# A change to a kernel

A Trainium2 kernel in Tile for eight cores. Each change is traced through the code before it is run; then its result is given, and at the end why.

## The inputs

From the reference program:

~~~python
D_MODEL = 1024
BATCH = 1
SEQ = 4096
DEPTH = 1
CHUNK = 64
Q_BLOCK = 128
FOX_HEADS = 8
FOX_HEAD_DIM = 64
FOX_WIDTH = FOX_HEADS * FOX_HEAD_DIM
RET_HEADS = 4
RET_HEAD_DIM = 128
RET_WIDTH = RET_HEADS * RET_HEAD_DIM
D_MIX = FOX_WIDTH + RET_WIDTH
SPLIT_SIZES = [FOX_WIDTH, FOX_WIDTH, FOX_WIDTH, FOX_WIDTH, FOX_HEADS, RET_WIDTH, RET_WIDTH, RET_WIDTH, RET_WIDTH]
D_IN = sum(SPLIT_SIZES)
ROPE_BASE = 10000.0
NORM_EPS = 1e-6
GN_EPS = 1e-5
kernel_name = "hybrid_fox_retention_block"
_drawn_inputs = setup_float32
def setup_float32(seed: int = 0) -> dict:
    key = jax.random.key(0)
    kx, kg1, kin, kfb, kout, kg2 = jax.random.split(key, 6)
    x = jax.random.normal(kx, (BATCH, SEQ, D_MODEL), jnp.float32)
    pre_norm_gain = 1.0 + 0.02 * jax.random.normal(kg1, (DEPTH, D_MODEL), jnp.float32)
    w_in = jax.random.normal(kin, (DEPTH, D_MODEL, D_IN), jnp.float32) * (D_MODEL ** -0.5)
    fox_forget_bias = jnp.linspace(1.0, 6.0, FOX_HEADS, dtype=jnp.float32)[None, :] + 0.01 * jax.random.normal(kfb, (DEPTH, FOX_HEADS), jnp.float32)
    w_out = jax.random.normal(kout, (DEPTH, D_MIX, D_MODEL), jnp.float32) * (D_MIX ** -0.5)
    post_norm_gain = 1.0 + 0.02 * jax.random.normal(kg2, (DEPTH, D_MODEL), jnp.float32)
    return {"x": x, "pre_norm_gain": pre_norm_gain, "w_in": w_in, "fox_forget_bias": fox_forget_bias, "w_out": w_out, "post_norm_gain": post_norm_gain}
def setup_float32(seed=0):
    import zlib
    import numpy as np
    out = dict(_drawn_inputs(seed))
    spreads = {}
    factors = {}
    for name, (base, spread) in spreads.items():
        noise = np.random.default_rng([zlib.crc32(name.encode()), seed]).standard_normal(out[name].shape)
        drawn = base * np.exp(spread * noise) if base else spread * noise
        out[name] = __import__('jax').numpy.asarray(drawn.astype(out[name].dtype))
    for name, factor in factors.items():
        out[name] = (out[name] * factor).astype(out[name].dtype)
    return out
def setup_inputs():
    return {k: jnp.asarray(v).astype(jnp.bfloat16) for k, v in setup_float32(0).items()}
~~~

## The kernel

This version passes the check below.

~~~python
import numpy as np
import ml_dtypes
import concourse.bass as bass
import concourse.tile as tile
from concourse import mybir
from concourse.libnrt import (
    PhysicalAddress,
    crosses_d2d,
    get_dma_mask_from_physical,
    logical_to_physical_core_id,
)
from concourse.kernels.custom_comms.mesh import (
    tile_mesh_allgather_device,
    tile_mesh_alltoall_device,
)
BF = mybir.dt.bfloat16
F32 = mybir.dt.float32
ACT = mybir.ActivationFunctionType
ALU = mybir.AluOpType
AX = mybir.AxisListType
GROUPS = [list(range(8))]
NP_BF = ml_dtypes.bfloat16
AXES = ("core_a", "core_b", "hbm")
VW = 68
def input_shard_spec():
    return {"x": (None, AXES, None)}
def _tables():
    lg = np.log1p(-np.exp(np.linspace(np.log(1.0 / 32), np.log(1.0 / 512), 4)))
    inv = 1.0 / (10000.0 ** (np.arange(64) / 64.0))
    ang = np.arange(4096)[:, None] * inv[None, :]
    cos, sin = np.cos(ang), np.sin(ang)
    rope = np.stack([cos, -sin, sin], 1).reshape(8, 4, 128, 3, 64).transpose(0, 2, 1, 3, 4)
    rope = np.ascontiguousarray(rope.reshape(8, 128, 768)).astype(NP_BF)
    i = np.arange(128)
    sc = 128.0 ** -0.5
    dec = np.zeros((128, 4, 4, 128))
    for h in range(4):
        for d in range(4):
            m = np.exp(lg[h] * np.abs(128 * d + i[None, :] - i[:, None]))
            if d == 0:
                m = m * ((i[:, None] // 64) <= (i[None, :] // 64))
            dec[:, h, d, :] = m * sc
    dec = dec.reshape(128, 2048).astype(NP_BF)
    loc = np.arange(512)
    qdec = np.exp(lg[:, None] * (loc[None, :] + 1.0))
    qdec = np.broadcast_to(qdec.reshape(1, 2048), (128, 2048)).astype(NP_BF)
    kdec = np.exp(lg[None, None, :] * (511.0 - (np.arange(4)[None, :, None] * 128 + i[:, None, None]))) * sc
    kdec = kdec.reshape(128, 16).astype(np.float32)
    wst = np.zeros((8, 8, 4))
    for r in range(8):
        for s in range(r):
            wst[r, s] = np.exp(lg * 512.0 * (r - 1 - s))
    wst = np.broadcast_to(wst.reshape(8, 1, 32), (8, 128, 32)).astype(np.float32)
    tri = (i[:, None] <= i[None, :]).astype(NP_BF)
    ident = np.eye(128).astype(NP_BF)
    neg = np.where(i[:, None] > i[None, :], -1e30, 0.0).astype(NP_BF)
    ones = np.ones((128, 128)).astype(NP_BF)
    blk = np.zeros((128, 2))
    blk[:64, 0] = 1
    blk[64:, 1] = 1
    cst = np.concatenate([tri, ident, neg, ones, blk.astype(NP_BF)], axis=1)
    return rope, dec, np.ascontiguousarray(qdec), kdec, np.ascontiguousarray(wst), cst
def kernel(tc, ins, outs):
    nc = tc.nc
    out = outs[0]
    rope_np, dec_np, qdec_np, kdec_np, wst_np, cst_np = _tables()
    rope_d = nc.inline_tensor(rope_np, name="ropetab")
    dec_d = nc.inline_tensor(dec_np, name="dectab")
    qdec_d = nc.inline_tensor(qdec_np, name="qdectab")
    kdec_d = nc.inline_tensor(kdec_np, name="kdectab")
    wst_d = nc.inline_tensor(wst_np, name="wsttab")
    cst_d = nc.inline_tensor(cst_np, name="csttab")
    x = ins["x"][0]
    w_in = ins["w_in"][0].rearrange("(k p) c -> p k c", p=128)
    w_out = ins["w_out"][0].rearrange("(k p) c -> p k c", p=128)
    pid = nc.sync.partition_id()
    from contextlib import ExitStack
    with ExitStack() as es:
        cp = es.enter_context(tc.sbuf_pool(name="const", bufs=1))
        wk = es.enter_context(tc.sbuf_pool(name="work", bufs=2))
        pp = es.enter_context(tc.sbuf_pool(name="pt", bufs=3))
        ps_s = es.enter_context(tc.psum_pool(name="ps_s", bufs=2))
        ps_a = es.enter_context(tc.psum_pool(name="ps_a", bufs=1))
        ps_g = es.enter_context(tc.psum_pool(name="ps_g", bufs=2))
        def T(name, shape, dt=BF, tag="", bufs=None):
            return cp.tile(shape, dt, name=name, tag=tag or name, bufs=bufs)
        xin = T("xin", [128, 4, 1024])
        cst = T("cst", [128, 514])
        g1b = T("g1b", [128, 1024])
        nc.scalar.dma_start(out=cst[:, 0:256], in_=cst_d[:, 0:256])
        for t in range(4):
            nc.sync.dma_start(out=xin[:, t, :], in_=x[t * 128:(t + 1) * 128, :])
        nc.scalar.dma_start(out=g1b[:], in_=ins["pre_norm_gain"][0:1, :].broadcast_to([128, 1024]))
        nc.scalar.dma_start(out=cst[:, 256:514], in_=cst_d[:, 256:514])
        tri, ident, neg, ones = cst[:, 0:128], cst[:, 128:256], cst[:, 256:384], cst[:, 384:512]
        def wload(name, c0, n, eng):
            t = T(name, [128, 8, n], tag="w" if n == 512 else "", bufs=4 if n == 512 else None)
            for k in ((0, 4), (4, 8)) if name == "wfv" else ((0, 8),):
                eng.dma_start(out=t[:, k[0]:k[1]], in_=w_in[:, k[0]:k[1], c0:c0 + n])
            return t
        wfv = wload("wfv", 1024, 512, nc.sync)
        wff = wload("wff", 2048, 8, nc.gpsimd)
        fbb = T("fbb", [128, 8])
        nc.gpsimd.dma_start(out=fbb[:], in_=ins["fox_forget_bias"][0:1, :].broadcast_to([128, 8]))
        wfk = wload("wfk", 512, 512, nc.sync)
        wfq = wload("wfq", 0, 512, nc.sync)
        wrk = wload("wrk", 2568, 512, nc.sync)
        rope = T("rope", [128, 4, 3, 64])
        nc.sync.dma_start(out=rope[:], in_=rope_d[bass.ds(pid, 1)].rearrange("o p (t c d) -> p (o t) c d", t=4, c=3))
        kdec = T("kdec", [128, 4, 4], F32)
        nc.sync.dma_start(out=kdec[:], in_=kdec_d[:, :].rearrange("p (t h) -> p t h", t=4))
        wst = T("wst", [128, 8, 4], F32)
        nc.sync.dma_start(out=wst[:], in_=wst_d[bass.ds(pid, 1)].rearrange("o p (r h) -> p (o r) h", r=8))
        wrv = wload("wrv", 3080, 512, nc.sync)
        wrq = wload("wrq", 2056, 512, nc.sync)
        dq = T("dq", [128, 8, 512])
        dec, qdec = dq[:, 0:4], dq[:, 4:8]
        nc.sync.dma_start(out=dec, in_=dec_d[:, :].rearrange("p (h c) -> p h c", h=4))
        nc.sync.dma_start(out=qdec, in_=qdec_d[:, :].rearrange("p (h c) -> p h c", h=4))
        wrz = wload("wrz", 3592, 512, nc.sync)
        wfz = wload("wfz", 1536, 512, nc.sync)
        wo = T("wo", [128, 8, 1024])
        nc.sync.dma_start(out=wo[:], in_=w_out)
        g2b = T("g2b", [128, 1024])
        nc.sync.dma_start(out=g2b[:], in_=ins["post_norm_gain"][0:1, :].broadcast_to([128, 1024]))
        mhalf = T("mhalf", [128, 16], F32)
        nc.vector.memset(mhalf[:], -0.5)
        def rsqrt(o, i, n):
            nc.gpsimd.tensor_tensor(out=o, in0=i, in1=mhalf[:, 0:n], op=ALU.pow)
        ENG = mybir.EngineType
        I32 = mybir.dt.int32
        LIMIT = 60.0
        from collections import deque
        from itertools import chain
        es.enter_context(tc.manual_schedule(engines={ENG.PE, ENG.Activation, ENG.DVE, ENG.Pool}))
        xT = T("xT", [128, 8, 512])
        KT = T("KT", [128, 8, 512])
        QT = T("QT", [128, 8, 512])
        nc.gpsimd.memset(QT[64:128].rearrange("p r c -> p (r c)").bitcast(F32), 0.0)
        v_send = T("v_send", [128, 8, 4, VW], tag="vsz")
        one32 = T("one32", [128, 32], F32)
        nc.vector.memset(one32[:], 1.0)
        pf = ps_a.tile([128, 4, 8], F32, name="acc0")
        warm = T("warm", [128, 1], F32)
        nc.scalar.activation(warm[:], one32[:, 0:1], ACT.Square)
        ring = {"wide": True, "n": 0}
        def gtile(shape, dt=F32):
            ring["n"] += 1
            if ring["wide"] == "s" or ring["wide"] and ring["n"] % 2:
                return ps_s.tile(shape, dt, name="st")
            return ps_g.tile(shape, dt, name="g")
        def proj_mm(p, w, t, ks=range(8)):
            for k in ks:
                nc.tensor.matmul(p[:], lhsT=xT[:, k, t * 128:(t + 1) * 128], rhs=w[:, k, :], start=(k == 0), stop=(k == 7))
        def proj_nat(w, t):
            p = gtile([128, 512], F32)
            proj_mm(p, w, t)
            return p
        def norm_stat(t):
            ssq = wk.tile([128, 1], F32, name="ssq", bufs=4)
            if t != 1:
                sq = wk.tile([128, 1024], BF, name="y")
                nc.scalar.activation(sq[:], xin[:, t, :], ACT.Square, accum_out=ssq[:])
            else:
                sqv = wk.tile([128, 1024], BF, name="y")
                nc.vector.scalar_tensor_tensor(out=sqv[:], in0=xin[:, t, :], scalar=1.0, in1=xin[:, t, :], op0=ALU.mult, op1=ALU.mult, accum_out=ssq[:])
            return ssq
        def norm_rstd(ssq):
            ms = wk.tile([128, 1], F32, name="ms", bufs=4)
            nc.vector.tensor_scalar(ms[:], ssq[:], 1.0 / 1024, 1e-6, op0=ALU.mult, op1=ALU.add)
            rstd = wk.tile([128, 1], F32, name="rstd", bufs=4)
            rsqrt(rstd[:], ms[:], 1)
            return rstd
        def norm_scale(t, rstd):
            xs = wk.tile([128, 1024], BF, name="xs")
            nc.vector.scalar_tensor_tensor(out=xs[:], in0=xin[:, t, :], scalar=rstd[:], in1=g1b[:], op0=ALU.mult, op1=ALU.mult)
            return xs
        def norm_tr(t, xs):
            pt = gtile([128, 8, 128], BF)
            for k in range(8):
                nc.tensor.transpose(pt[:, k, :], xs[:, k * 128:(k + 1) * 128], ident)
            nc.scalar.copy(out=xT[:, :, t * 128:(t + 1) * 128], in_=pt[:])
        def v_tile(t):
            for k in range(8):
                nc.tensor.matmul(pf[:, t, :], lhsT=xT[:, k, t * 128:(t + 1) * 128], rhs=wff[:, k, :], start=(k == 0), stop=(k == 7), skip_group_check=True)
            p = proj_nat(wfv, t)
            nc.vector.tensor_copy(out=v_send[:, :, t, 0:64], in_=p[:].rearrange("p (h d) -> p h d", h=8))
        sqs = [norm_stat(t) for t in (0, 1, 2, 3)]
        rstds = [norm_rstd(q) for q in sqs[:2]]
        xs0 = norm_scale(0, rstds[0])
        xs1 = norm_scale(1, rstds[1])
        rstds += [norm_rstd(q) for q in sqs[2:]]
        norm_tr(0, xs0)
        norm_tr(1, xs1)
        xs2 = norm_scale(2, rstds[2])
        v_tile(0)
        norm_tr(2, xs2)
        xs3 = norm_scale(3, rstds[3])
        norm_tr(3, xs3)
        nc.gpsimd.memset(v_send[:, :, :, 64:VW], 2.0)
        nc.gpsimd.memset(KT[64:128].rearrange("p r c -> p (r c)").bitcast(F32), 0.0)
        nc.gpsimd.memset(KT[64:66, :, :], 1.0)
        for t in range(1, 4):
            v_tile(t)
        fl = T("fl", [128, 4, 8], F32)
        nc.vector.tensor_tensor(out=fl[:], in0=pf[:], in1=fbb[:].unsqueeze(1).broadcast_to([128, 4, 8]), op=ALU.add)
        fa = T("fa", [128, 32], F32)
        flf = fl[:].rearrange("p t h -> p (t h)")
        nc.scalar.activation(fa[:], flf, ACT.Abs)
        fe = T("fe", [128, 32], F32)
        nc.scalar.activation(fe[:], fa[:], ACT.Exp, scale=-1.0)
        fln = T("fln", [128, 32], F32)
        nc.scalar.activation(fln[:], fe[:], ACT.Ln, bias=1.0)
        logf = T("logf", [128, 4, 8], F32)
        nc.vector.scalar_tensor_tensor(out=logf[:].rearrange("p t h -> p (t h)"), in0=flf, scalar=0.0, in1=fln[:], op0=ALU.min, op1=ALU.subtract)
        lf_th = logf[:].rearrange("p t h -> p h t")
        nc.vector.tensor_copy(out=v_send[:, :, :, 65], in_=lf_th)
        nc.vector.tensor_tensor(out=v_send[:, :, :, 66], in0=lf_th, in1=v_send[:, :, :, 65], op=ALU.subtract)
        Vr = T("Vr", [128, 32, VW])
        tile_mesh_alltoall_device(tc, Vr[:].rearrange("p (r t) c -> p r (t c)", r=8), v_send[:].rearrange("p r t c -> p r (t c)"), replica_groups=GROUPS)
        for which, w in ((1, wfk), (0, wfq)):
            qk_send = T(f"qk_send{which}", [64, 8, 512], tag="big", bufs=2)
            for m in range(4):
                p = gtile([128, 512], F32)
                for k in range(8):
                    nc.tensor.matmul(p[:], lhsT=w[:, k, m * 128:(m + 1) * 128], rhs=xT[:, k, :], start=(k == 0), stop=(k == 7))
                sc = 1.0 if which else 0.125
                nc.scalar.activation(qk_send[:, 2 * m, :], p[0:64, :], ACT.Copy, scale=sc)
                nc.vector.tensor_scalar(qk_send[:, 2 * m + 1, :], p[64:128, :], sc, None, op0=ALU.mult)
            tile_mesh_alltoall_device(tc, (KT if which else QT)[0:64], qk_send[:], replica_groups=GROUPS)
        qT = T("qT", [128, 4, 512])
        kT = T("kT", [128, 4, 512])
        kd = T("kd", [128, 4, 512], tag="kdz")
        rv = T("rv", [128, 4, 512])
        def rope_in(p):
            pb = wk.tile([128, 4, 2, 64], BF, name="pb", tag="on")
            nc.scalar.copy(out=pb[:].rearrange("p h c d -> p (h c d)"), in_=p[:])
            return pb
        def rope_mul(which, t, pb):
            a = wk.tile([128, 4, 2, 64], BF, name="rota")
            bb = wk.tile([128, 4, 2, 64], BF, name="rotb")
            nc.vector.tensor_tensor(out=a[:].rearrange("p h c d -> p (h c) d"), in0=pb[:].rearrange("p h c d -> p (h c) d"), in1=rope[:, t, 0:1, :].broadcast_to([128, 8, 64]), op=ALU.mult)
            for c in range(2):
                nc.vector.tensor_tensor(out=bb[:, :, c, :], in0=pb[:, :, 1 - c, :], in1=rope[:, t, 1 + c:2 + c, :].broadcast_to([128, 4, 64]), op=ALU.mult)
            rot = wk.tile([128, 512], BF, name="rot")
            nc.vector.tensor_tensor(out=rot[:], in0=a[:].rearrange("p h c d -> p (h c d)"), in1=bb[:].rearrange("p h c d -> p (h c d)"), op=ALU.add)
            if which:
                for h in range(4):
                    nc.vector.tensor_scalar(kd[:, t, h * 128:(h + 1) * 128], rot[:, h * 128:(h + 1) * 128], kdec[:, t, h:h + 1], None, op0=ALU.mult)
            return rot
        def ret_tr(which, t, rot, eng):
            pt = gtile([128, 4, 128], BF)
            for h in range(4):
                nc.tensor.transpose(pt[:, h, :], rot[:, h * 128:(h + 1) * 128], ident)
            dst = (kT if which else qT)[:, :, t * 128:(t + 1) * 128]
            if eng == "act":
                nc.scalar.copy(out=dst, in_=pt[:])
            else:
                nc.vector.tensor_copy(out=dst, in_=pt[:])
        pn = ps_a.tile([128, 3, 32], F32, name="acc0")
        hl = T("hl", [128, 2, 32])
        rows = T("rows", [64, 128])
        negc = T("negc", [128, 32], F32)
        cg = T("cg", [128, 32], F32)
        def c_mm():
            pc = gtile([128, 2, 32], F32)
            for a, m in ((0, tri), (1, ones)):
                for c in (65, 66):
                    nc.tensor.matmul(pc[:, a, :], lhsT=m, rhs=Vr[:, :, c], start=(c == 65), stop=(c == 66), skip_group_check=True)
            cc = T("cc", [128, 2, 32], F32)
            nc.vector.tensor_copy(out=cc[:], in_=pc[:])
            incl = T("incl", [128, 32], F32)
            nc.vector.tensor_tensor_scan(out=incl[:], data0=one32[:], data1=cc[:, 1, :], initial=0.0, op0=ALU.mult, op1=ALU.add)
            nc.vector.tensor_tensor(out=cg[:], in0=incl[:], in1=cc[:, 1, :], op=ALU.subtract)
            nc.vector.tensor_tensor(out=cg[:], in0=cg[:], in1=cc[:, 0, :], op=ALU.add)
            nc.vector.tensor_scalar(negc[:], cg[:], -1.0, None, op0=ALU.mult)
        def qk_prod(r):
            prod = wk.tile([64, 2, 512], BF, name="xs")
            nc.vector.tensor_tensor(out=prod[:], in0=QT[0:64, r:r + 2, :], in1=KT[0:64, r:r + 2, :], op=ALU.mult)
            return prod
        def qk_norm_mm(col, r, prod):
            for i in range(8):
                nc.tensor.matmul(pn[:, col, 4 * r + i:4 * r + i + 1], lhsT=prod[:, i // 4, (i % 4) * 128:(i % 4 + 1) * 128], rhs=ones[0:64, 0:1], start=True, stop=True, skip_group_check=True)
        def r_rows():
            rr = T("rr", [128, 32], F32)
            nc.vector.tensor_tensor(out=rr[:], in0=cg[:], in1=pn[:, 0, :], op=ALU.subtract)
            nc.vector.tensor_copy(out=hl[:, 0, :], in_=rr[:])
            nc.vector.tensor_tensor(out=hl[:, 1, :], in0=rr[:], in1=hl[:, 0, :], op=ALU.subtract)
        def r_put(dst):
            pr = gtile([64, 128], BF)
            nc.tensor.transpose(pr[:], hl[:].rearrange("p a j -> p (a j)"), ident)
            nc.vector.tensor_copy(out=rows[:], in_=pr[:])
            for a in range(2):
                nc.sync.dma_start(
                    out=dst[64 + a:65 + a].rearrange("o r (t i) -> o (r t) i", t=4),
                    in_=rows[32 * a:32 * a + 32, :])
        e_all = T("e_all", [128, 8, 512], tag="w", bufs=4)
        def sq_piece(i):
            src = (KT if i < 4 else QT)[0:64, 2 * (i % 4):2 * (i % 4) + 2, :]
            t = wk.tile([64, 2, 512], BF, name="sqp", tag="y")
            nc.scalar.activation(t[:], src, ACT.Square)
            return t
        def sq_mm(i, t):
            qk_norm_mm(2 if i < 4 else 1, 2 * (i % 4), t)
        prev = None
        sqt = {}
        for t in range(4):
            p = proj_nat(wrk, t)
            if t == 3:
                sq_mm(1, sqt.pop(1))
            rot = rope_mul(1, t, rope_in(p))
            if t > 1:
                sqt[2 * t - 4] = sq_piece(2 * t - 4)
            if prev is not None:
                ret_tr(1, t - 1, prev, "dve")
            prev = rot
            p = proj_nat(wrv, t)
            if t > 1:
                sq_mm(2 * t - 4, sqt.pop(2 * t - 4))
            nc.scalar.copy(out=rv[:, t, :], in_=p[:])
            if t > 1:
                sqt[2 * t - 3] = sq_piece(2 * t - 3)
        pe = ps_a.tile([128, 4, 128], F32, name="acc1")
        def e_mm():
            for h in range(4):
                for t in range(4):
                    nc.tensor.matmul(pe[:, h, :], lhsT=kd[:, t, h * 128:(h + 1) * 128], rhs=rv[:, t, h * 128:(h + 1) * 128], start=(t == 0), stop=(t == 3), skip_group_check=True)
            e_send = T("e_send", [128, 512])
            nc.scalar.copy(out=e_send[:], in_=pe[:].rearrange("p h d -> p (h d)"))
            tile_mesh_allgather_device(tc, e_all[:], e_send[:], "R p f -> S p R f", replica_groups=GROUPS)
        p = proj_nat(wrq, 0)
        sq_mm(3, sqt.pop(3))
        ret_tr(1, 3, prev, "act")
        e_mm()
        rot = rope_mul(0, 0, rope_in(p))
        sqt[4], sqt[5] = sq_piece(4), sq_piece(5)
        c_mm()
        pr0 = qk_prod(0)
        pr2 = qk_prod(2)
        p = proj_nat(wrq, 1)
        ret_tr(0, 0, rot, "act")
        pb1 = rope_in(p)
        p = proj_nat(wrq, 2)
        sq_mm(4, sqt.pop(4))
        sq_mm(5, sqt.pop(5))
        sqt[6], sqt[7] = sq_piece(6), sq_piece(7)
        qk_norm_mm(0, 0, pr0)
        qk_norm_mm(0, 2, pr2)
        pr4 = qk_prod(4)
        pr6 = qk_prod(6)
        pb2 = rope_in(p)
        rot = rope_mul(0, 1, pb1)
        p = proj_nat(wrq, 3)
        qk_norm_mm(0, 4, pr4)
        qk_norm_mm(0, 6, pr6)
        sq_mm(6, sqt.pop(6))
        sq_mm(7, sqt.pop(7))
        ret_tr(0, 1, rot, "act")
        r_rows()
        nm = T("nm", [128, 2])
        nc.vector.tensor_reduce(out=nm[:], in_=pn[:, 1:3, :], op=ALU.max, axis=AX.X)
        pb3 = rope_in(p)
        p_r0 = ps_g.tile([128, 512], F32, name="g")
        ring["wide"] = "s"
        proj_mm(p_r0, wrz, 0, range(0, 4))
        r_put(QT)
        pm = gtile([1, 2, 128], F32)
        for c in range(2):
            nc.tensor.matmul(pm[:, c, :], lhsT=nm[:, c:c + 1], rhs=ident, start=True, stop=True, skip_group_check=True)
        mm = T("mm", [1, 4], F32)
        nc.vector.tensor_reduce(out=mm[:, 0:2], in_=pm[:], op=ALU.max, axis=AX.X)
        nc.vector.tensor_tensor(out=mm[:, 2:3], in0=mm[:, 0:1], in1=mm[:, 1:2], op=ALU.mult)
        unsafe = T("unsafe", [1, 1], I32)
        nc.vector.tensor_scalar(unsafe[:], mm[:, 2:3], (0.5 * LIMIT) ** 2, None, op0=ALU.is_gt)
        proj_mm(p_r0, wrz, 0, range(4, 8))
        def true_max():
            nc.vector.tensor_copy(out=hl[:, 0, :], in_=negc[:])
            nc.vector.tensor_tensor(out=hl[:, 1, :], in0=negc[:], in1=hl[:, 0, :], op=ALU.subtract)
            r_put(KT)
            nc.vector.memset(QT[64:66], 1.0)
            rr = T("rrm", [128, 32], F32)
            qf, kf = QT[:].rearrange("p r c -> p (r c)"), KT[:].rearrange("p r c -> p (r c)")
            with tc.For_i(0, 8) as r:
                m4 = wk.tile([128, 4], F32, name="m4", bufs=1)
                for t in range(4):
                    n = (t + 1) * 128
                    p = gtile([128, 512], F32)
                    nc.tensor.matmul(p[:, 0:n], lhsT=qf[:, bass.ds(r * 512 + t * 128, 128)], rhs=kf[:, bass.ds(r * 512, n)], start=True, stop=False, skip_group_check=True)
                    nc.tensor.matmul(p[:, n - 128:n], lhsT=neg, rhs=ident, start=False, stop=True, skip_group_check=True)
                    nc.vector.tensor_reduce(out=m4[:, t:t + 1], in_=p[:, 0:n], op=ALU.max, axis=AX.X)
                with tc.For_i(0, r) as rk:
                    x4 = wk.tile([128, 4], F32, name="x4", bufs=1)
                    for t in range(4):
                        p = gtile([128, 512], F32)
                        nc.tensor.matmul(p[:], lhsT=qf[:, bass.ds(r * 512 + t * 128, 128)], rhs=kf[:, bass.ds(rk * 512, 512)], start=True, stop=True)
                        nc.vector.tensor_reduce(out=x4[:, t:t + 1], in_=p[:], op=ALU.max, axis=AX.X)
                    nc.vector.tensor_tensor(out=m4[:], in0=m4[:], in1=x4[:], op=ALU.max)
                nc.vector.tensor_copy(out=rr[:, bass.ds(r * 4, 4)], in_=m4[:])
            nc.vector.tensor_scalar(rr[:], rr[:], -1.0, None, op0=ALU.mult)
            nc.vector.tensor_copy(out=hl[:, 0, :], in_=rr[:])
            nc.vector.tensor_tensor(out=hl[:, 1, :], in0=rr[:], in1=hl[:, 0, :], op=ALU.subtract)
            r_put(QT)
            nc.vector.memset(KT[64:66], 1.0)
        o_recvs = [None] * 4
        def units(b):
            us, room = [], [0, 0]
            for j in range(32):
                rj, tj = divmod(j, 4)
                rm = rj if tj <= b else rj + 1
                if rm > 7:
                    continue
                if rm < 4:
                    us.append([(j, rm, 0)])
                    continue
                n = 8 - rm
                bank = next((k for k in range(2) if room[k] >= n), None)
                if bank is None:
                    us.append([])
                    room, bank = [4, 4], 0
                c0 = 4 * bank + 4 - room[bank]
                us[-1].append((j, rm, c0 - rm))
                room[bank] -= n
            return us
        accs = {}
        def av(b, unit, P):
            if b not in accs:
                accs[b] = [ps_a.tile([128, 4, 65], F32, name=f"acc{i}") for i in range(2)]
            for j, rm, sh in unit:
                for r in range(rm, 8):
                    c0 = (r + sh) * 128
                    nc.tensor.matmul(accs[b][r // 4][:, r % 4, :], lhsT=P[:, c0:c0 + 128], rhs=Vr[:, j, 0:65], start=(j == 0 and r % 4 == 0), stop=(j == 4 * r + b), skip_group_check=True)
        def qk(b, unit):
            st = ps_s.tile([128, 1024], F32, name="st")
            P = pp.tile([128, 1024], BF, name="P")
            for j, rm, sh in unit:
                rj, tj = divmod(j, 4)
                lhs = KT[:, rj, tj * 128:(tj + 1) * 128]
                for hf in range(2):
                    r0, r1 = max(rm, 4 * hf), 4 * hf + 4
                    if r0 >= r1:
                        continue
                    diag = tj == b and r0 <= rj < r1
                    nc.tensor.matmul(st[:, (r0 + sh) * 128:(r1 + sh) * 128], lhsT=lhs, rhs=QT[:, r0:r1, b * 128:(b + 1) * 128], start=True, stop=not diag, skip_group_check=True)
                    if diag:
                        nc.tensor.matmul(st[:, (rj + sh) * 128:(rj + sh + 1) * 128], lhsT=ident, rhs=neg, start=False, stop=True, skip_group_check=True)
            for j, rm, sh in unit:
                c0, c1 = (rm + sh) * 128, (8 + sh) * 128
                nc.scalar.activation(P[:, c0:c1], st[:, c0:c1], ACT.Exp, bias=negc[:, j:j + 1])
            return P
        def o_done(b):
            o_send = wk.tile([128, 8, 64], BF, name="o_send")
            for hf in range(2):
                rec = wk.tile([128, 4], F32, name="rec")
                nc.vector.reciprocal(rec[:], accs[b][hf][:, :, 64])
                nc.vector.tensor_tensor(out=o_send[:, 4 * hf:4 * hf + 4, :], in0=accs[b][hf][:, :, 0:64], in1=rec[:].unsqueeze(2).broadcast_to([128, 4, 64]), op=ALU.mult)
            o_recvs[b] = exchange_o(b, o_send)
            sent[b] = sched["now"]
        def attention():
            pend = []
            def flush():
                b, u, P, last = pend.pop(0)
                av(b, u, P)
                if last:
                    o_done(b)
            for b in range(4):
                us = units(b)
                for u in us:
                    pend.append((b, u, qk(b, u), u is us[-1]))
                    if len(pend) > 2:
                        flush()
                    n = sum(8 - rm for _, rm, _ in u)
                    yield b, n * 102, n * 107 + 60 * len(u)
            while pend:
                yield 3, 600, 1000
                flush()
        szr = T("szr", [128, 4, 512], tag="kdz")
        szf = T("szf", [128, 4, 512], tag="vsz")
        mixT = T("mixT", [128, 8, 512], tag="w", bufs=4)
        scd = T("scd", [128, 4, 1280], tag="p12")
        soff = (0, 512, 896, 1152)
        qg = T("qg", [128, 4, 512])
        ew = e_all
        def gate(w, g, t):
            p = gtile([128, 512], F32)
            for k in (0, 2, 4):
                proj_mm(p, w, t, range(k, k + 2))
                yield ("mid", 525)
            proj_mm(p, w, t, range(6, 8))
            gate_fin(p, g, t)
            yield 525
        def gate_fin(p, g, t):
            th = wk.tile([128, 512], BF, name="th", tag="th")
            nc.scalar.activation(th[:], p[:], ACT.Tanh, scale=0.5)
            nc.vector.scalar_tensor_tensor(out=g[:, t, :], in0=th[:], scalar=1.0, in1=p[:], op0=ALU.add, op1=ALU.mult)
        def to_mixT(src, e0, t):
            pt = gtile([128, 4, 128], BF)
            for h in range(4):
                nc.tensor.transpose(pt[:, h, :], src[:, h * 128:(h + 1) * 128], ident)
            nc.vector.tensor_copy(out=mixT[:, e0:e0 + 4, t * 128:(t + 1) * 128], in_=pt[:])
        def ret_out(t, res):
            p = gtile([128, 4, 128], F32)
            for h in range(4):
                for a in range(t + 1):
                    nc.tensor.matmul(p[:, h, :], lhsT=scd[:, h, soff[a] + (t - a) * 128:soff[a] + (t - a + 1) * 128], rhs=rv[:, a, h * 128:(h + 1) * 128], start=(a == 0), stop=False, skip_group_check=True)
                nc.tensor.matmul(p[:, h, :], lhsT=qg[:, h, t * 128:(t + 1) * 128], rhs=ew[:, 0, h * 128:(h + 1) * 128], start=False, stop=True, skip_group_check=True)
                if h < 3:
                    yield ("mid", (t + 2) * 66)
            oret = wk.tile([128, 4, 128], F32, name="oret")
            nc.vector.tensor_copy(out=oret[:], in_=p[:])
            yield (t + 2) * 66
            st6 = wk.tile([128, 4, 6], F32, name="st6")
            mv = wk.tile([128, 4, 2], F32, name="mv")
            for h in range(4):
                nc.vector.bn_stats(st6[:, h, :], oret[:, h, :])
            for h in range(4):
                nc.vector.bn_aggr(mv[:, h, :], st6[:, h, :])
            ve = wk.tile([128, 4], F32, name="ve")
            nc.vector.tensor_scalar(ve[:], mv[:, :, 1], 4.0, 4e-5, op0=ALU.mult, op1=ALU.add)
            rs = wk.tile([128, 4], F32, name="rs")
            rsqrt(rs[:], ve[:], 4)
            yield ("free", 2500)
            on = wk.tile([128, 512], BF, name="on")
            for h in range(4):
                nc.vector.tensor_scalar(on[:, h * 128:(h + 1) * 128], oret[:, h, :], mv[:, h, 0:1], rs[:, h:h + 1], op0=ALU.subtract, op1=ALU.mult)
            mr = wk.tile([128, 512], BF, name="mr")
            nc.vector.tensor_tensor(out=mr[:], in0=on[:], in1=szr[:, t, :], op=ALU.mult)
            res.append(mr)
        ov = out[0].rearrange("(r t p) d -> t p r d", r=8, t=4)
        def gather_y(cc, sems, t, y, y_all, s, enter):
            for arm in tc.SwitchCoreId([ENG.Pool, ENG.SP], n=128):
                rank = arm.logical % 8
                base = arm.logical - rank
                phys = [logical_to_physical_core_id(base + r, arm.node_id_4) for r in range(8)]
                adr = [PhysicalAddress.from_phys(p, node_id=arm.node_id_4) for p in phys]
                mask = [get_dma_mask_from_physical(p, phys[0]) for p in phys]
                far = [int(crosses_d2d(a.pnc, adr[0].pnc)) for a in adr]
                if rank == 0:
                    nc.sync.dma_start(out=ov[t][:, 0, s], in_=y[:, s])
                    if enter:
                        cc.wait_entry_barrier(synchronizes=[y_all[:]])
                    for grp in range(2):
                        cores = [r for r in range(1, 8) if far[r] == grp]
                        if not cores:
                            continue
                        runs = []
                        for r in cores:
                            if runs and runs[-1][1] == r:
                                runs[-1][1] = r + 1
                            else:
                                runs.append([r, r + 1])
                        cc.wait_inc(sems[grp], sum(bin(mask[r]).count("1") for r in cores), acquire=[y_all[:, a - 1:e - 1] for a, e in runs])
                        for a, e in runs:
                            nc.sync.dma_start(out=ov[t][:, a:e, s], in_=y_all[:, a - 1:e - 1])
                else:
                    cc.remote_dma(y_all[:, rank - 1, :], y[:, s], remote_sem=sems[far[rank]], pid=adr[0].pnc, routing_id=adr[0].rid, dma_engine_mask=mask[rank])
        def gather_tile(t, y):
            y_all = T("y_all", [128, 7, 1024], tag="big", bufs=2)
            with tc.collective(replica_groups=GROUPS, shared_outs=[y_all[:]], sems=2, alternate_barrier_sems=True) as cc:
                gather_y(cc, cc.sems, t, y, y_all, slice(0, 1024), True)
        final = {}
        def open_final():
            o3 = T("o_recv3", [128, 8, 64])
            y2 = T("y_all", [128, 7, 1024], tag="big", bufs=2)
            y3 = [T("y_a", [128, 7, 512], tag="dq"), T("y_b", [128, 7, 512], tag="w", bufs=4)]
            cc = es.enter_context(tc.collective(replica_groups=GROUPS, shared_outs=[o3[:], y2[:], y3[0][:], y3[1][:]], sems=7))
            final.update(cc=cc, o=o3, y={2: y2, 3: y3})
        def exchange_o(b, o_send):
            if b < 3:
                o_recv = T(f"o_recv{b}", [128, 8, 64])
                tile_mesh_alltoall_device(tc, o_recv[:], o_send[:], replica_groups=GROUPS)
                return o_recv
            if not final:
                pump(drain=True)
                open_final()
            cc = final["cc"]
            inc = cc.remote_dma_broadcast_einops(final["o"][:], o_send[:], remote_sem=cc.sems[0], rearrange="R P S F -> S P R F")
            cc.wait_inc(cc.sems[0], inc, acquire=[final["o"][:]])
            return final["o"]
        def out_tile(t):
            mf = wk.tile([128, 512], BF, name="mf")
            nc.vector.tensor_tensor(out=mf[:], in0=o_recvs[t][:].rearrange("p h d -> p (h d)"), in1=szf[:, t, :], op=ALU.mult)
            yield ("lag", 2000 if t < 3 else 300)
            to_mixT(mf, 0, t)
            yield ("lag", 1500 if t < 3 else 300)
            ph = []
            ss2 = wk.tile([128, 2], F32, name="ss2")
            y = None
            for n in range(2):
                p = gtile([128, 512], F32)
                for es in ((4, 5), (6, 7), (0, 1), (2, 3)):
                    for e in es:
                        nc.tensor.matmul(p[:], lhsT=mixT[:, e, t * 128:(t + 1) * 128], rhs=wo[:, e, n * 512:(n + 1) * 512], start=(e == 4), stop=(e == 3))
                    if es != (2, 3):
                        yield ("mid", 525)
                while sched["out"] not in (None, t):
                    yield ("lag", 300)
                if y is None:
                    y = wk.tile([128, 1024], BF, name="y")
                s = slice(n * 512, (n + 1) * 512)
                nc.scalar.activation(y[:, s], p[:], ACT.Square, accum_out=ss2[:, n:n + 1])
                yt = wk.tile([128, 512], F32, name="yt")
                nc.vector.tensor_tensor(out=yt[:], in0=p[:], in1=g2b[:, s], op=ALU.mult)
                ph.append(yt)
                yield 525
            ms = wk.tile([128, 1], F32, name="ms", bufs=4)
            nc.vector.tensor_tensor(out=ms[:], in0=ss2[:, 0:1], in1=ss2[:, 1:2], op=ALU.add)
            nc.vector.tensor_scalar(ms[:], ms[:], 1.0 / 1024, 1e-6, op0=ALU.mult, op1=ALU.add)
            rstd = wk.tile([128, 1], F32, name="rstd", bufs=4)
            rsqrt(rstd[:], ms[:], 1)
            if t < 3:
                yield ("free", 2000)
            for n in range(2):
                s = slice(n * 512, (n + 1) * 512)
                nc.vector.scalar_tensor_tensor(out=y[:, s], in0=ph[n][:], scalar=rstd[:], in1=xin[:, t, s], op0=ALU.mult, op1=ALU.add)
                if t == 3:
                    gather_y(final["cc"], final["cc"].sems[3 + 2 * n:5 + 2 * n], t, y, final["y"][3][n], s, False)
            if t == 2:
                gather_y(final["cc"], final["cc"].sems[1:3], t, y, final["y"][2], slice(0, 1024), False)
            elif t < 2:
                gather_tile(t, y)
        def scores():
            for h in range(4):
                nc.vector.tensor_tensor(out=qg[:, h], in0=qT[:, h], in1=qdec[:, h], op=ALU.mult)
                for a in range(4):
                    n = (4 - a) * 128
                    p = gtile([128, 512], F32)
                    nc.tensor.matmul(p[:, 0:n], lhsT=kT[:, h, a * 128:(a + 1) * 128], rhs=qT[:, h, a * 128:512], start=True, stop=True)
                    nc.vector.tensor_tensor(out=scd[:, h, soff[a]:soff[a] + n], in0=p[:, 0:n], in1=dec[:, h, 0:n], op=ALU.mult)
                    yield n / 1.95
        def state_in():
            for c in range(4):
                r2 = slice(2 * c, 2 * c + 2)
                nc.gpsimd.tensor_tensor(out=ew[:, r2].rearrange("p r (h d) -> p (r h) d", h=4), in0=e_all[:, r2].rearrange("p r (h d) -> p (r h) d", h=4), in1=wst[:, r2].rearrange("p r h -> p (r h)").unsqueeze(2).broadcast_to([128, 8, 128]), op=ALU.mult)
            for n in (4, 2, 1):
                nc.gpsimd.tensor_tensor(out=ew[:, 0:n, :], in0=ew[:, 0:n, :], in1=ew[:, n:2 * n, :], op=ALU.add)
        def weave(main, side):
            for d in main:
                yield d if isinstance(d, tuple) else ("mid", d)
                e = next(side, None)
                if e is not None:
                    yield ("mid", e)
            yield from side
        sched = {"now": 0.0, "budget": 0.0, "mid": None, "out": None, "mixed": set()}
        main, ready = deque(), []
        def ret_task(t):
            mr = []
            yield from ret_out(t, mr)
            yield ("lag", 3500)
            to_mixT(mr[0], 4, t)
            sched["mixed"].add(t)
            yield 260
        def out_task(t):
            if t < 3:
                sched["out"] = t
            if t == 2 and not final:
                open_final()
            yield from out_tile(t)
            sched["out"] = None
        def late_tr(t, pb):
            rot = rope_mul(0, t, pb)
            yield ("lag", 2500)
            ret_tr(0, t, rot, "dve")
            yield 260
        main.extend([
            late_tr(2, pb2),
            late_tr(3, pb3),
            gate(wfz, szf, 0),
            weave(chain(gate(wrz, szr, 1), gate(wfz, szf, 1)), scores()),
            ret_task(0),
            ret_task(1),
            gate(wrz, szr, 2),
            gate(wfz, szf, 2),
            ret_task(2),
            gate(wrz, szr, 3),
            ret_task(3),
            gate(wfz, szf, 3),
        ])
        def pick():
            for i, (at, task, free) in enumerate(ready):
                if at <= sched["now"] and (free or not sched["mid"]):
                    return ready.pop(i)[1], free
            if sched["mid"]:
                return sched["mid"], False
            return (main.popleft(), False) if main else None
        def pump(drain=False):
            while sched["budget"] > 0 or drain:
                task = pick()
                if task is None:
                    if drain and ready:
                        sched["now"] = min(r[0] for r in ready)
                        continue
                    return
                task, free = task
                d = next(task, None)
                if not free:
                    sched["mid"] = None
                if d is None:
                    continue
                kind, ns = d if isinstance(d, tuple) else ("go", d)
                if kind in ("lag", "free"):
                    ready.append((sched["now"] + ns, task, kind == "free"))
                    continue
                sched["budget"] -= ns
                sched["now"] += ns
                if kind == "mid":
                    sched["mid"] = task
                else:
                    ready.insert(0, (sched["now"], task, False))
        RATIO = (0.7, 0.65, 0.6, 0.42)
        sent = {}
        state_in()
        with tc.If(nc.values_load(unsafe[0:1, 0:1], min_val=0, max_val=1) > 0):
            true_max()
        ring["wide"] = False
        gate_fin(p_r0, szr, 0)
        for b, pe_ns, act_ns in attention():
            t = min(sent, default=3)
            if t < 3 and sched["now"] - sent[t] > 9000 and t in sched["mixed"] and sched["out"] is None:
                del sent[t]
                sched["out"] = t
                ready.insert(0, (0.0, out_task(t), True))
            if o_recvs[2] is not None and not final and 1 not in sent and sched["out"] is None:
                open_final()
            sched["budget"] += max(RATIO[b] * pe_ns, act_ns - pe_ns)
            sched["now"] += pe_ns
            pump()
        ring["wide"] = True
        if 2 in sent:
            ready.append((0.0, out_task(2), True))
        ready.append((sched["now"] + 4500, out_task(3), True))
        pump(drain=True)
~~~

## The check

Each version is built for the chip and then run in the instruction-level simulator with its race detector on. The run must end, and the outputs must be finite and agree with the reference within bounds. A version can fail by a data race, a semaphore race, a deadlock, NaN or inf, wrong values, a read of memory that it has not written, or a refusal by the build. The simulator fills memory that was never written with NaN and refuses most reads of bytes that still belong to an earlier tile. Tile gives a tile its slot at its first write; tiles of one tag take their slots in the order in which the code first writes them, while other ready work may be reordered; a deadlock over slots is found when the kernel is built.

## Change 1, to the kernel above

~~~diff
--- before.py
+++ after.py
@@ -362,7 +362,7 @@
         pb3 = rope_in(p)
         p_r0 = ps_g.tile([128, 512], F32, name="g")
         ring["wide"] = "s"
-        proj_mm(p_r0, wrz, 0, range(0, 4))
+        proj_mm(p_r0, wrz, 0, range(0, 2))
         r_put(QT)
         pm = gtile([1, 2, 128], F32)
         for c in range(2):
@@ -372,7 +372,9 @@
         nc.vector.tensor_tensor(out=mm[:, 2:3], in0=mm[:, 0:1], in1=mm[:, 1:2], op=ALU.mult)
         unsafe = T("unsafe", [1, 1], I32)
         nc.vector.tensor_scalar(unsafe[:], mm[:, 2:3], (0.5 * LIMIT) ** 2, None, op0=ALU.is_gt)
-        proj_mm(p_r0, wrz, 0, range(4, 8))
+        proj_mm(p_r0, wrz, 0, range(2, 8))
+        p_f0 = ps_g.tile([128, 512], F32, name="g")
+        proj_mm(p_f0, wfz, 0)
         def true_max():
             nc.vector.tensor_copy(out=hl[:, 0, :], in_=negc[:])
             nc.vector.tensor_tensor(out=hl[:, 1, :], in0=negc[:], in1=hl[:, 0, :], op=ALU.subtract)
@@ -634,13 +636,15 @@
             for n in (4, 2, 1):
                 nc.gpsimd.tensor_tensor(out=ew[:, 0:n, :], in0=ew[:, 0:n, :], in1=ew[:, n:2 * n, :], op=ALU.add)
         def weave(main, side):
+            while sched["qT"] < 4:
+                yield ("lag", 200)
             for d in main:
                 yield d if isinstance(d, tuple) else ("mid", d)
                 e = next(side, None)
                 if e is not None:
                     yield ("mid", e)
             yield from side
-        sched = {"now": 0.0, "budget": 0.0, "mid": None, "out": None, "mixed": set()}
+        sched = {"now": 0.0, "budget": 0.0, "mid": None, "qT": 2, "out": None, "mixed": set()}
         main, ready = deque(), []
         def ret_task(t):
             mr = []
@@ -660,15 +664,15 @@
             rot = rope_mul(0, t, pb)
             yield ("lag", 2500)
             ret_tr(0, t, rot, "dve")
+            sched["qT"] += 1
             yield 260
         main.extend([
             late_tr(2, pb2),
             late_tr(3, pb3),
-            gate(wfz, szf, 0),
-            weave(chain(gate(wrz, szr, 1), gate(wfz, szf, 1)), scores()),
+            gate(wrz, szr, 1),
+            weave(chain(gate(wfz, szf, 1), gate(wrz, szr, 2)), scores()),
             ret_task(0),
             ret_task(1),
-            gate(wrz, szr, 2),
             gate(wfz, szf, 2),
             ret_task(2),
             gate(wrz, szr, 3),
@@ -713,6 +717,7 @@
             true_max()
         ring["wide"] = False
         gate_fin(p_r0, szr, 0)
+        gate_fin(p_f0, szf, 0)
         for b, pe_ns, act_ns in attention():
             t = min(sent, default=3)
             if t < 3 and sched["now"] - sent[t] > 9000 and t in sched["mixed"] and sched["out"] is None:
~~~

### Trace

1. The hunks in order:
- `proj_mm(p_r0, wrz, 0, range(0, 2))`: the first part of the p_r0 group becomes shorter, one ps_g bank.
- `proj_mm(p_r0, wrz, 0, range(2, 8))`, then a new `p_f0` from ps_g (tag "g", bufs=2) with the full `wfz` projection of token tile 0.
- `weave` gains `while sched["qT"] < 4: yield ("lag", 200)`.
- `sched` gains `"qT": 2`, and `late_tr` adds 1.
- The `main` list loses `gate(wfz, szf, 0)`, has `gate(wrz, szr, 1)` before weave, and weaves `wfz` 1 with `wrz` 2. The later `gate(wrz, szr, 2)` goes.
- `gate_fin(p_f0, szf, 0)` is added after the If. It touches szf (tag "vsz", shared with v_send) and th.

2. The k ranges are 0..1 then 2..7, so each k occurs once. `start=(k == 0)` falls in the first call and `stop=(k == 7)` in the second. Between them PE does the `pr` transpose and the `pm` matmuls. Could these clear p_r0's written bits? The Trainium skill's PSUM page says `first_mm` clears one bank over the written quadrants. `ring["wide"] = "s"` puts pr and pm in ps_s, which is a different bank. This group stays intact.

3. Does p_f0 get a slot? PSUM: ps_s 2×2 banks, ps_a 2, ps_g 2, total 8, unchanged. p_r0 and p_f0 take both "g" slots. The earlier holders are gtile results up to `ret_tr(0, 0, rot, "act")` and `proj_nat(wrq, 3)`. Their readers (`rope_in`, the scalar copy, the c_mm copy) are all written earlier on ACT or DVE and wait on nothing from p_f0, so the slot becomes free.
The next question is whether another "g" tile is requested before both gate_fin calls. `r_put`, `pm` and every gtile in `true_max` run with wide "s" and use ps_s. `state_in` uses no PSUM. `ring["wide"] = False` comes after, followed at once by `gate_fin(p_r0...)` and `gate_fin(p_f0...)`. The first qk uses ps_s. No slot cycle arises.

4. Who writes wfz before p_f0 reads it? `wfz = wload("wfz", 1536, 512, nc.sync)`. It is the eighth "w" tile, after wfv, wfk, wfq, wrk, wrv, wrq and wrz, on four slots. It needs a fourth release among the first group, and the last of those is wrk, whose reads end with `proj_nat(wrk, 3)`, well before p_f0 on PE. The SP loads ahead of it need wfv, wfk and wfq, also finished. The SP DMAs of `r_put(QT)` are written after all loads. PE waiting for wfz therefore closes no cycle. The operands are bf16 SBUF into an fp32 bank, 512 columns, which is legal.

5. gate_fin for f0: `th` has two slots in wk, and the second call takes the second. The Tanh reads PSUM on ACT, then DVE reads p as its only PSUM tensor input, with th in SBUF. The bank is ordered by the data dependency through th.
The output szf[:, 0] is the first write to szf, and its slot belonged to v_send. v_send's last reader is the first alltoall. c_mm already consumes its result Vr, and the alltoall was issued long before on every core without needing anything after this point. The first write waits for a release that must come. szr first writes the kd slot in `gate_fin(p_r0, szr, 0)`; kd's last reader is e_mm, as before.

6. The weave guard is the sharpest suspicion. A "lag" puts the task in `ready`, and then `pick` can do `main.popleft()`, which would start `ret_task(0)` reading scd before scores has written it. Does the guard ever fire? The schedule is deterministic, so it can be run.
- units(0): j=0 gives rm=0, n=8, pe=816, act=916. now=816, budget=571.2. late_tr(2) and late_tr(3) each go to lag, due at 3316. gate(wrz,1) takes 525 twice: now=1866, budget=-478.8, mid set.
- j=1: rm=1, n=7, pe=714, budget +499.8=21, now=2580. Gate third step: now=3105, budget=-504.
- j=2: budget -4.2, now=3819, no step.
- j=3: budget 495.6, now=4533. The late tasks are due but not free while mid is set, so the gate does its fourth step, "go": now=5058, budget=-29.4, mid cleared.

7. j=4: rj=1, tj=0, rm=1, n=7: budget 470.4, now=5772. The gate entry returns None. late_tr(2), due at 3316, runs: ret_tr, qT=3, 260. Its end is consumed. late_tr(3) then runs: qT=4, 260, budget=-49.6, now=6292. Only then can weave be popped, since due ready entries come before `main.popleft()`. At its first step `sched["qT"]` is 4 and the loop body never runs. The suspicion closes: qT holds all four tiles when scores reads `qT[:, h]`, and weave is not lagged behind ret_task(0).

8. Inside weave: the gate holds one "g" tile across mids and each score takes the other. `chain` has 8 main steps against 16 score steps, and the rest come from `yield from side`. These "go" steps go back to ready[0] already due, so ret_task(0) starts only after scd is complete. At the chain boundary the first gate's gate_fin has been issued before the second gate's gtile, so at most two "g" tiles are alive.

9. Are the gate rows written before they are read? szr: row 0 from p_r0, 1 from the first gate, 2 from weave, 3 from the later gate, ahead of ret_task 0, 1, 2, 3. szf: row 0 from p_f0, 1 from weave, 2 before ret_task(2), 3 last. out_task(0..2) in the loop needs `t in sched["mixed"]`, which follows those gates. out_task(3) needs `o_recvs[3]`, and its final pump comes after main drains. Every row is written exactly once.

10. Does the re-pacing endanger `y_b` (tag "w"), which needs a slot after e_all and mixT? wrv and wrq serve those two, leaving wrz as a candidate. Main work through ret_task(1) is the same as before: one 2100 ns gate, the two-gate weave, two ret tasks. After that point `gate(wrz, szr, 2)` is gone, so gate(wrz,3) is reached about 2100 ns of side budget earlier. out_task(0) and out_task(1) start by `sent` plus 9000 and `mixed`, whose inputs are hardly moved. open_final therefore meets wrz at or nearer its last read than in the passing pacing. The internal acquisition by the collective is not printed, so this stays a residual risk with a favourable direction.

11. The `on` slots: pb2 and pb3 hold both until the late_tr steps read them. `rope_mul` is issued in the first late_tr step, before any ret_out `on`. Nothing moved there.

12. Weighing: no fault found. The riskiest new access is p_f0 holding the second ps_g bank across the If; `ring["wide"] = "s"` together with gate_fin before any pump closes it. The scheduling guard is inert by the trace in steps 6 and 7. The remaining doubt is the slot timing of y_b. The forecast is a pass.

Verdict before the run: it passes the check (chance of passing: 88 in 100).

### Result

The version passed the check.

## Why change 1 passed

A near version read memory that it had not written, or went out of bounds:

~~~text
concourse.bass_interp.WorkerFailure: Worker process crashed during simulation: 1 (exit code 1), 2 (exit code 1), 3 (exit code 1), 4 (exit code 1), 5 (exit code 1), 6 (exit code 1), 7 (exit code 1), 8 (exit code 1)
Worker 1 raised RuntimeError: Attempt to read data for sbuf tensor qT_445 (id: 60) accessed memory that's partially uninitialized
(The other workers' errors are in this exception's `raised`, and on stderr.)
~~~

From that version to this one:

~~~diff
--- before.py
+++ after.py
@@ -637,4 +637,6 @@
                 nc.gpsimd.tensor_tensor(out=ew[:, 0:n, :], in0=ew[:, 0:n, :], in1=ew[:, n:2 * n, :], op=ALU.add)
         def weave(main, side):
+            while sched["qT"] < 4:
+                yield ("lag", 200)
             for d in main:
                 yield d if isinstance(d, tuple) else ("mid", d)
@@ -643,5 +645,5 @@
                     yield ("mid", e)
             yield from side
-        sched = {"now": 0.0, "budget": 0.0, "mid": None, "out": None, "mixed": set()}
+        sched = {"now": 0.0, "budget": 0.0, "mid": None, "qT": 2, "out": None, "mixed": set()}
         main, ready = deque(), []
         def ret_task(t):
@@ -663,12 +665,13 @@
             yield ("lag", 2500)
             ret_tr(0, t, rot, "dve")
+            sched["qT"] += 1
             yield 260
         main.extend([
             late_tr(2, pb2),
             late_tr(3, pb3),
-            weave(chain(gate(wrz, szr, 1), gate(wfz, szf, 1)), scores()),
+            gate(wrz, szr, 1),
+            weave(chain(gate(wfz, szf, 1), gate(wrz, szr, 2)), scores()),
             ret_task(0),
             ret_task(1),
-            gate(wrz, szr, 2),
             gate(wfz, szf, 2),
             ret_task(2),
~~~

The place most easily broken is the first read of `qT` in `scores()`: `nc.vector.tensor_tensor(out=qg[:, h], in0=qT[:, h], in1=qdec[:, h], op=ALU.mult)` covers all 512 columns. Before attention only `ret_tr(0, 0, ...)` and `ret_tr(0, 1, ...)` have written columns 0 to 255. The rest comes from `late_tr`, after `yield ("lag", 2500)`.

In the near version `weave` directly follows the two `late_tr` tasks. They lag at now=816, due at 3316. The first budget, 571.2, pays one 525 gate step and leaves 46.2, so the next step enters `scores()` at now=1341. The message fits: `qT_445` "partially uninitialized"; it does not name the instruction, likely this multiply.

Here `gate(wrz, szr, 1)` stands between them. Its four 525 steps end at now=5058; both transposes are then due, and `pick` takes due ready entries before `main.popleft()`, so `qT` is full before `weave` starts. By hand count the `sched["qT"]` loop never fires. In the near order it would lag `weave`, and `main.popleft()` would start `ret_task(0)` before `scores()` writes `scd` (not run).

The deciding rule has two parts: by the code, the order in which `pump` steps the generators fixes program order, and Tile orders a read only after writes that come earlier in that order.

On a chip. No chip run of this version is shown, and a pass in the simulator leaves that open.

The trace in hindsight. The forecast was right. Steps 6 and 7 decided it, and every budget and now value in them recounts. Step 10 rested on the collective's unprinted acquisition; the pass settles its `y_b` slot doubt for this build. Step 6 also saw that a firing guard would let `ret_task(0)` overtake `scores()`.

To carry over. When work is taken out from between a lagged producer and its consumer in a trace-time scheduler like this one, run the budget and clock by hand until the consumer is first popped. Check also which task `main.popleft()` would start if a new guard did lag.
